# A change to a kernel

A Trainium2 kernel in raw Bass. Each change is traced through the code before it is run; then its result is given, and at the end why.

## The inputs

From the reference program:

~~~python
D_MODEL = 1024
BATCH = 1
SEQ = 512
DEPTH = 1
A_HEADS = 8
A_HEAD_DIM = 64
A_WIDTH = A_HEADS * A_HEAD_DIM
MOBA_BLOCK = 256
MOBA_TOPK = 3
MOBA_QCHUNK = 32
ROPE_THETA = 10000.0
B_HEADS = 4
B_HEAD_DIM = 128
B_WIDTH = B_HEADS * B_HEAD_DIM
MLSTM_CHUNK = 64
CONV_WIDTH = 4
D_FF = ((8 * D_MODEL + 3 * 256 - 1) // (3 * 256)) * 256
NORM_EPS = 1e-6
IN_SIZES = [A_WIDTH, A_WIDTH, A_WIDTH,
            2 * B_WIDTH,
            B_WIDTH, B_WIDTH,
            B_HEADS, B_HEADS,
            D_MODEL, D_MODEL]
IN_WIDTH = sum(IN_SIZES)
IN_SPLITS = [int(s) for s in np.cumsum(IN_SIZES)[:-1]]
CHUNK = 64
QBLK = 128
A_QBLK = CHUNK
HEAD_DIM = 64
A_DIM = A_HEADS * HEAD_DIM
IDX_HEADS = 8
IDX_DIM = 64
TOPK_MAX = 256
B_HEADS_2 = 8
B_DIM = B_HEADS_2 * HEAD_DIM
C_HEADS = 4
C_HEAD_DIM = 128
C_DIM = C_HEADS * C_HEAD_DIM
N_MEM = 256
N_BRANCH = 3
D_FF_2 = ((8 * D_MODEL // 3 + 255) // 256) * 256
REL_BUCKETS = 32
REL_MAX_DIST = 128
EPS = 1e-6
N_IN = sum(SPLIT_SIZES)
def setup_inputs(seed=0):
    out = dict(first_inputs(seed))
    for name, value in second_inputs(seed + 1).items():
        if name != "x":
            out[name + "_2"] = value
    return out
def setup_inputs(seed=0):
    import zlib
    import numpy as np
    out = dict(_drawn_inputs(seed))
    spreads = {}
    factors = {'b_igate': 64.0,
     'mlstm_norm_g': 3.429,
     'b_gate_2': 8.0,
     'g_mem_2': 8.0,
     'g_mix_post_2': 3.449,
     'g_ffn_pre_2': 3.342,
     'g_ffn_post_2': 16.196,
     'rel_bias_2': 4.226}
    for name, (base, spread) in spreads.items():
        noise = np.random.default_rng([zlib.crc32(name.encode()), seed]).standard_normal(out[name].shape)
        drawn = base * np.exp(spread * noise) if base else spread * noise
        out[name] = __import__('jax').numpy.asarray(drawn.astype(out[name].dtype))
    for name, factor in factors.items():
        out[name] = (out[name] * factor).astype(out[name].dtype)
    return out
~~~

## The kernel

This version passes the check below. Parts that the changes do not touch are left out, as marked.

~~~python
from contextlib import ExitStack, contextmanager
import numpy as np
import concourse.bass as bass
from concourse import mybir
from concourse.alu_op_type import AluOpType as ALU
F32 = mybir.dt.float32
F32R = mybir.dt.float32r
BF16 = mybir.dt.bfloat16
ACT = mybir.ActivationFunctionType
AX = mybir.AxisListType
P = 128
T = 512
QT = T // P
DM = 1024
KT = DM // P
MEM = 256
FF = 2816
FT = FF // P
NHA, DA = 8, 64
NHB, DB = 4, 128
# ... lines 21 to 25 left out
DENSE_SCALE = float(np.float32(DB ** -0.5))
IW_SCALE = float(np.float32(NHA ** -0.5))
R = 3
AHEAD = R - 1
# ... lines 30 to 36 stand in the diff
UNITS = 0
for _name, _n in STAGES:
    FIRST[_name] = UNITS
    UNITS += _n
VEC = {}
# ... lines 42 to 47 left out
TAB = {}
# ... lines 49 to 63 left out
    def step(self, ins):
        self.mark(ins)
        self.eng.wait_ge(self.sem, self.value())
# ... lines 67 to 78 left out
def build(nc, stream, xT, memT, vecs, tabs, relb, outT):
    with ExitStack() as ctx, ExitStack() as work:
# ... lines 81 to 92 left out
        w_hi = fixed("w_hi", [P, R, DM], F32R)
        w_lo = fixed("w_lo", [P, R, DM], F32R)
        u_hi = fixed("u_hi", [P, KT, T], F32R)
        o3 = at("o3", [P, KT, T], F32, place[0] - KT * T * 4)
        u_lo = fixed("u_lo", [P, KT, T], F32R)
        hT = fixed("hT", [P, KT, T], F32)
        mk = fixed("mk", [P, NHB, MEM], F32)
        mv = fixed("mv", [P, MEM // P, T], F32)
# ... lines 101 to 105 left out
        small = fixed("small", [P, 16], F32)
# ... lines 107 to 110 left out
        ones = kept[:, TAB["ones"]:TAB["ones"] + P]
        negtri = kept[:, TAB["negtri"]:TAB["negtri"] + P]
        negones = kept[:, TAB["negones"]:TAB["negones"] + P]
        before = kept[:, TAB["before"]:TAB["before"] + P]
        upto = kept[:, TAB["upto"]:TAB["upto"] + P]
        def ar(name, shape, dt, kib):
            return at(name, shape, dt, arena + int(kib * K))
        tmp = [ar(f"tmp{i}", [P, T], F32, 99 + 2 * i) for i in range(6)]
# ... lines 119 to 143 left out
        bq = ar("bq", [P, 4, T], F32, 0)
        bk = ar("bk", [P, 4, T], F32, 8)
        bv = ar("bv", [P, QT, T], F32, 16)
        y2b_hi = ar("y2b_hi", [P, 4, T], F32R, 0)
        y2b_lo = ar("y2b_lo", [P, 4, T], F32R, 8)
        aq = ar("aq", [P, 4, T], F32, 24)
        ak = ar("ak", [P, 4, T], F32, 32)
        av = ar("av", [P, QT, T], F32, 40)
        y2a_hi = ar("y2a_hi", [P, 4, T], F32R, 24)
        y2a_lo = ar("y2a_lo", [P, 4, T], F32R, 32)
        cq = ar("cq", [P, 4, T], F32, 48)
        y2c_hi = ar("y2c_hi", [P, 4, T], F32R, 48)
        y2c_lo = ar("y2c_lo", [P, 4, T], F32R, 56)
        iq = ar("iq", [P, 4, T], F32, 64)
# ... lines 158 to 165 left out
        bias = ar("bias", [P, NHA, T], F32, 83)
        st = [ar(f"st{i}", [P, T], F32, 64 + 2 * i) for i in range(4)]
        m2_hi = ar("m2_hi", [P, KT, T], F32R, 83)
# ... lines 169 to 174 stand in the diff
        buckets = ar("buckets", [32, 640], F32, 60)
        relb_in = ar("relb_in", [32, NHA], F32, 63)
        gvals = ar("gvals", [NHA, 640], F32, 64)
        ps = ctx.enter_context(nc.psum_tensor("ps", [P, 8, T], F32))
# ... lines 179 to 182 left out
        lo_ready = sem("lo_ready")
        w_used = sem("w_used")
        bank_free = [sem(f"bank_free{b}") for b in range(8)]
        loads = {n: sem(f"ld_{n}") for n in ("x", "mem", "vec", "kept", "masks", "rope", "bias_in", "g1", "g2", "bias", "ikdup")}
        dve_step = sem("dve_step")
        act_step = sem("act_step")
# ... lines 189 to 191 left out
        def named(n):
            if n not in nsem:
                nsem[n] = sem(n)
            return nsem[n]
# ... lines 196 to 199 left out
        def of_norm(name, kind, value):
            before_it = NORMS.index(name) * PER_NORM[kind] if kind in PER_NORM else SPLITS.index(name) * KT
            return named("norm_" + kind), before_it + value
        A_STEPS = [(h, t) for h in range(NHA) for t in range(QT)]
        C_STEPS = [(h, t) for h in range(NHB) for t in range(QT)]
# ... lines 205 to 239 left out
        def _(pool):
# ... lines 241 to 245 left out
            for t in range(UNITS // R * R, UNITS):
                pool.wait_ge(hi_ready, t + 1)
                pool.tensor_tensor(w_lo[:, t % R], w_raw[:, t % R], w_hi[:, t % R].bitcast(F32), ALU.subtract)\
                    .then_inc(lo_ready, 1)
        @block.tensor
        def _(pe):
            uses = [Tally(pe, bank_free[b]) for b in range(8)]
            mine = Tally(pe, pe_step)
            def acquire(b):
                v = uses[b].value()
                if not (isinstance(v, int) and v == 0):
                    pe.wait_ge(bank_free[b], v)
                uses[b].use()
            def split_mm(out, wh, wl, xh, xl, start, stop):
# ... lines 260 to 275 stand in the diff
                if q % 4 == 0:
                    pe.wait_ge(lo_ready, t + 1)
                    acquire(b)
                for k in range(2 * (q % 4), 2 * (q % 4) + 2):
                    c = slice(k * P, k * P + P)
                    m = split_mm(ps[:, b, :], w_hi[:, t % R, c], w_lo[:, t % R, c], u_hi[:, k], u_lo[:, k],
# ... lines 282 to 288 stand in the diff
                        if j == 0 and k2 == 0:
                            acquire(b)
                        k = 2 * j + k2
                        m = split_mm(ps[:, b, :], xh[:, k, i * P:i * P + P], xl[:, k, i * P:i * P + P],
                                     w_hi[:, t % R, k2 * T:k2 * T + T], w_lo[:, t % R, k2 * T:k2 * T + T],
                                     k == 0, k == KT - 1)
                m.then_inc(w_used, 1)
            def up_unit(t, slot, yh, yl, base=2):
                pe.wait_ge(lo_ready, t + 1)
                for n2 in range(2):
                    acquire(base + n2)
                    for k in range(4):
                        c = slice((4 * n2 + k) * P, (4 * n2 + k + 1) * P)
                        m = split_mm(ps[:, base + n2, :], w_hi[:, slot, c], w_lo[:, slot, c], yh[:, k], yl[:, k],
                                     k == 0, k == 3)
# ... lines 304 to 318 stand in the diff
                        for j in range(turn):
# ... lines 320 to 341 stand in the diff
                        def dyn(side, j=j):
# ... lines 343 to 348 stand in the diff
                pe.wait_ge(*of_norm(name, "acc", 1))
                pe.matmul(ps[:, 2, 0:n], ones, tmp_acc(name), start=True, stop=True).then_inc(named("norm_ms"), 1)
            def settle(banks):
# ... lines 352 to 358 stand in the diff
                settle([2, 3, 4, 5])
                for i in range(n + 4):
# ... lines 361 to 379 left out
                    if i < n:
# ... lines 381 to 383 left out
                        m = pe.matmul(ps[:, 2 + i % 2, 0:nk], head_q(h, t), head_k(h, nk), start=True, stop=not adds)
                        for j, (c0, c1, add) in enumerate(adds):
                            m = pe.matmul(ps[:, 2 + i % 2, c0:c1], identb[:, :], add, start=False,
# ... lines 387 to 393 stand in the diff
                return 6 + (h // 2) % 2, 64 * (h % 2), 64 * (h % 2) + 64
# ... lines 395 to 397 left out
                return lambda h, nk: x[64 * (h % 2):64 * (h % 2) + 64, h // 2, 0:nk]
# ... lines 399 to 404 stand in the diff
            acquire(5)
# ... lines 406 to 413 stand in the diff
            tokens("vb", [2, 3, 4, 5], u_hi, u_lo)
# ... lines 415 to 418 left out
            pe.wait_ge(loads["rope"], 64)
# ... lines 420 to 430 left out
            acquire(2)
            for t in range(QT):
# ... lines 433 to 438 stand in the diff
                  .then_inc(named("bc_negm"), 1)
                acquire(6)
# ... lines 441 to 443 left out
                for i in range(QT + 1):
# ... lines 445 to 452 left out
                    if i >= 1:
# ... lines 454 to 460 left out
                        pe.matmul(ps[:, 5, j * P:T], ones, x, start=j == 0, stop=j == QT - 1)\
# ... lines 462 to 472 stand in the diff
                [(consts, 3), (named("rope_done"), 8), (named("va_copied"), 4)], "gate1b")
# ... lines 474 to 478 left out
                up_unit(u + j, (u + j) % R, yh, yl, 2 * (j % 2))
# ... lines 480 to 487 stand in the diff
            tiles("iq", 4, u_hi, u_lo, ready=("n_mix2", "lo"))
            tiles("ikw", 1, u_hi, u_lo)
# ... lines 490 to 496 left out
            pe.wait_ge(loads["ikdup"], 16)
            for s, (t, h) in enumerate(I_STEPS):
                b = 2 + s % 4
                acquire(b)
# ... lines 501 to 524 stand in the diff
                    acquire(b)
                    r = slice(64 * (h % 2), 64 * (h % 2) + 64)
# ... lines 527 to 548 stand in the diff
                        acquire(bo)
# ... lines 550 to 568 left out
            with repeat(pe, 4, [(uses[b], 2) for b in range(4)]) as i:
                for j, kind in enumerate("ggbggc"):
                    t, slot = i * 6 + (u + j), (u + j) % R
                    if kind == "g":
                        tile_unit(t, slot, j % 3, u_hi, u_lo)
                    else:
                        up_unit(t, slot, *((y2b_hi, y2b_lo) if kind == "b" else (y2c_hi, y2c_lo)))
            tiles_loop("out2", 8, m2_hi, m2_lo, ready=named("m2_lo_done"))
# ... lines 577 to 584 stand in the diff
        def _(act):
            own = Tally(act, act_step)
# ... lines 587 to 590 left out
            def feed(t, slot, turn):
                act.wait_ge(landed[slot], 16 * turn + 16)
                if not (isinstance(t, int) and t < R):
                    act.wait_ge(w_used, t - (R - 1))
                act.activation(w_hi[:, slot], w_raw[:, slot], ACT.Copy).then_inc(hi_ready, 1)
            def feed_after(t):
                if t + AHEAD < UNITS:
                    feed(t + AHEAD, (t + AHEAD) % R, (t + AHEAD) // R)
# ... lines 599 to 601 left out
            def norm_act(name, src, n):
                for k in range(KT):
                    square(name, src, n, k)
                root(name, n)
            def square(name, src, n, k):
                if k == 0:
                    own.step(act.activation(tmp[2][:, 0:n], src(k), ACT.Square))
                    act.sem_inc(named("norm_sq"), 1)
                else:
                    if k >= 3:
                        act.wait_ge(*of_norm(name, "add", k - 2))
                    act.activation(tmp[k % 2][:, 0:n], src(k), ACT.Square).then_inc(named("norm_sq"), 1)
            def root(name, n):
                act.wait_ge(*of_norm(name, "ms", 1))
                own.step(act.activation(tmp[3][:, 0:n], ps[:, 2, 0:n], ACT.Ln, scale=1.0 / DM, bias=small[:, 8:9]))
                act.sem_inc(bank_free[2], 1)
# ... lines 618 to 625 stand in the diff
                    feed_after(t)
                    act.wait_ge(w_used, t + 1)
                    b = (j + off) % 2
                    own.step(act.activation(dst(j), ps[:, b, 0:cols], func, scale=scale))
                    act.sem_inc(bank_free[b], 1)
                    act.sem_inc(named(name + "_copied"), 1)
            def token_copies(name, banks, dst):
                for j in range(4):
                    feed_after(FIRST[name] + j)
                act.wait_ge(w_used, FIRST[name] + 4)
                for i, b in enumerate(banks):
                    own.step(act.activation(dst[:, i], ps[:, b, :], ACT.Copy))
                    act.sem_inc(bank_free[b], 1)
                    act.sem_inc(named(name + "_copied"), 1)
# ... lines 640 to 655 left out
            def softmax_act(name, steps, keys, biased, opens_after, yhi, between=None):
                n = len(steps)
                for i in range(n + 5):
                    if between and i % 4 == 0 and i < n:
                        feed_after(FIRST[between] + i // 4)
                    s = i - 2
                    if 0 <= s < n:
                        nk = keys[steps[s][1]]
                        act.wait_ge(named(name + "_t"), s + 1)
                        if s >= 2:
                            act.wait_ge(named(name + "_av"), s - 1)
                        act.activation(probsT[s % 2][:, 0:nk], ps[:, 4 + s % 2, 0:nk], ACT.Copy)\
                           .then_inc(named(name + "_pt"), 1)
                    if i < n:
                        nk = keys[steps[i][1]]
                        c = i % 4
                        act.wait_ge(named(name + "_nb"), i + 1)
                        act.activation(probs[c][:, 0:nk], probs[c][:, 0:nk] if biased else ps[:, 2 + i % 2, 0:nk],
                                       ACT.Exp, bias=small[:, c:c + 1], scale=-1.0 if biased else 1.0,
                                       accum_out=small[:, 4 + c:5 + c]).then_inc(named(name + "_p"), 1)
                    s = i - 5
                    if s >= 0 and opens_after(*steps[s]) is not None:
                        y, b = opens_after(*steps[s])
                        act.wait_ge(named(name + "_av"), s + 1)
                        act.activation(yhi[:, y], ps[:, b, :], ACT.Copy).then_inc(named(name + "_yhi"), 1)
            def pair_end(h, t):
                return (h // 2, 6 + (h // 2) % 2) if h % 2 == 1 and t == QT - 1 else None
            def head_end(h, t):
# ... lines 684 to 688 left out
            act.wait_ge(loads["mem"], 16)
            norm_act("n_mem", lambda k: mem_in[:, k], MEM)
            norm_hi("n_mem", um_hi, MEM)
            act.wait_ge(loads["kept"], 16)
            act.wait_ge(loads["masks"], 16)
# ... lines 694 to 711 stand in the diff
            t = FIRST["gif"]
            feed_after(t)
            act.wait_ge(w_used, t + 1)
            own.step(act.activation(rows[:, 0, :], ps[0:4, 0, :], ACT.Copy))
            own.step(act.activation(rows[:, 1, :], ps[32:36, 0, :], ACT.Copy))
            act.sem_inc(bank_free[0], 1)
            act.sem_inc(named("rows_in"), 1)
            for j in range(8):
                t = FIRST["qkb"] + j
                feed_after(t)
                if j == 0:
                    act.wait_ge(named("rows_abs"), 1)
                    own.step(act.activation(rows[:, 2, :], rows[:, 2, :], ACT.Exp))
                    act.activation(rows[:, 2, :], rows[:, 2, :], ACT.Ln, bias=1.0).then_inc(named("rows_ln"), 1)
# ... lines 726 to 739 left out
            for j in range(8):
# ... lines 741 to 747 left out
                own.step(act.activation(tmp[j % 2][:, :], ps[:, j % 2, :], ACT.Copy,
                                        scale=DA ** -0.5 if j < 4 else 1.0))
# ... lines 750 to 756 left out
            for h in range(NHB):
# ... lines 758 to 761 left out
                act.sem_inc(bank_free[6], 1)
                for i in range(QT):
# ... lines 764 to 766 left out
                    if i % 3 == 0:
                        feed_after(FIRST["gate1a"] + 2 * h + i // 3)
# ... lines 769 to 776 stand in the diff
            act.wait_ge(named("yb_done"), 4)
            softmax_act("moba", A_STEPS, KEYS, False, pair_end, ya_hi, "gate1b")
# ... lines 779 to 788 left out
            def merge_act():
                u = FIRST["up2a"]
                sigmoids()
                for j in range(4):
                    feed_after(u + j)
                    for k in (2 * j, 2 * j + 1):
                        act.wait_ge(named("gate2a_copied"), k + 1)
                        act.activation(g2a[:, k], g2a[:, k], ACT.Sigmoid,
                                       bias=vec[:, VEC["bg"] + k:VEC["bg"] + k + 1]).then_inc(named("gate2a"), 1)
# ... lines 798 to 860 left out
            act.dma_start(bias[:, :, :], bass.AP(g_rep.tensor, 127, [[NHA * 640 - 1, P], [640, NHA], [1, T]]))\
               .then_inc(loads["bias"], 16)
# ... lines 863 to 865 left out
            act.wait_ge(w_used, t + 1)
            own.step(act.activation(ik[0:64, :], ps[0:64, 0, :], ACT.Copy))
            act.dma_start(ik[64:128, :], ik[0:64, :]).then_inc(loads["ikdup"], 16)
            own.step(act.activation(iwt[:, :], ps[64:64 + NHA, 0, :], ACT.Copy))
            act.sem_inc(bank_free[0], 1)
            act.sem_inc(named("iwt_done"), 1)
            act.sem_inc(named("iq_copied"), 1)
            act.wait_ge(named("iw_ps"), 1)
# ... lines 874 to 880 stand in the diff
                own.step(act.activation(tmp[2 + s % 2][:, 0:KEYS[t]], ps[:, 2 + s % 4, 0:KEYS[t]], ACT.Relu,
# ... lines 882 to 898 stand in the diff
                                            scale=DA ** -0.5 if q < 4 else 1.0))
                    act.sem_inc(bank_free[b], 1)
# ... lines 901 to 903 left out
                if s < n:
# ... lines 905 to 907 left out
                    own.step(act.activation(st[0][:, 0:w], st[0][:, 0:w], ACT.Exp))
# ... lines 909 to 916 stand in the diff
                    if j >= 2:
                        act.wait_ge(named("sb_av"), j - 1)
# ... lines 919 to 926 stand in the diff
                        act.activation(y2b_hi[:, h // 2], ps[:, pair_bank(h), :], ACT.Copy).then_inc(named("sb_yhi"), 1)
# ... lines 928 to 942 left out
        def _(dve):
            own = Tally(dve, dve_step)
# ... lines 945 to 955 left out
            def norm_split(name, gain, src, n, hi, lo):
                dve.wait_ge(*of_norm(name, "rs", 1))
                def low(k):
                    dve.wait_ge(*of_norm(name, "hi", k + 1))
                    step(dve.tensor_tensor(lo[:, k], tmp[4 + k % 2][:, 0:n], hi[:, k].bitcast(F32), ALU.subtract))
                    dve.sem_inc(named("norm_lo"), 1)
                for k in range(KT):
                    step(dve.scalar_tensor_tensor(out=tmp[4 + k % 2][:, 0:n], in0=src(k), scalar=v(gain, k),
                                                  in1=tmp[3][:, 0:n], op0=ALU.mult, op1=ALU.mult))
                    dve.sem_inc(named("norm_u"), 1)
# ... lines 966 to 981 stand in the diff
                        c = i % 4
                        src = ps[:, 2 + i % 2, 0:nk]
                        nb = small[:, c:c + 1]
                        dve.wait_ge(named(name + "_s"), i + 1)
                        if i >= 4:
                            dve.wait_ge(named(name + "_t"), i - 3)
                        if biased:
                            m = dve.tensor_tensor_reduce(probs[c][:, 0:nk], src, bias[:, h, T - nk:T], -1.0, 3.0e38,
                                                         ALU.add, ALU.min, nb)
                        else:
                            m = dve.tensor_reduce(nb, src, AX.X, ALU.max, negate=True)
                        m.then_inc(named(name + "_nb"), 1)
                    s = i - 1
                    if 0 <= s < n:
                        c, nk = s % 4, keys[steps[s][1]]
                        dve.wait_ge(named(name + "_p"), s + 1)
                        step(dve.reciprocal(small[:, 9 + c:10 + c], small[:, 4 + c:5 + c]))
                        dve.tensor_scalar(probs[c][:, 0:nk], probs[c][:, 0:nk], small[:, 9 + c:10 + c], None,
                                          ALU.mult).then_inc(named(name + "_pn"), 1)
                    s = i - 6
                    if s >= 0 and opens_after(*steps[s]) is not None:
                        y, b = opens_after(*steps[s])
                        dve.wait_ge(named(name + "_yhi"), y + 1)
                        step(dve.tensor_tensor(ylo[:, y], ps[:, b, :], yhi[:, y].bitcast(F32), ALU.subtract))
                        dve.sem_inc(bank_free[b], 1)
                        dve.sem_inc(named(name + "_y"), 1)
            def pair_end(h, t):
                return (h // 2, pair_bank(h)) if h % 2 == 1 and t == QT - 1 else None
            def head_end(h, t):
# ... lines 1011 to 1017 left out
            dve.sem_inc(named("n_mem_done"), 1)
# ... lines 1019 to 1135 left out
            def merge_dve():
# ... lines 1137 to 1144 left out
                made = Tally(dve, named("merge2_ge"))
                dve.sem_inc(named("merge2_gused"), 2)
                with repeat(dve, 4, [(own, 12), (made, 4)]) as i:
                    for br in range(2):
                        made.use()
                        made.use()
                        dve.wait_ge(named("merge2_ge"), made.value())
                        dve.wait_ge(w_used, i * 6 + (u + 3 * br + 3))
                        for g in range(2):
                            acc = tmp[2 + g][:, :].unsqueeze(1)
                            step(dve.tensor_tensor(tmp[4][:, :], ps[:, 2 + g, :], tmp[g][:, :], ALU.mult))
                            dve.sem_inc(bank_free[2 + g], 1)
                            before_it = g2a[:, bass.ds(i * 2 + g, 1)] if br == 0 else acc
                            step(dve.tensor_tensor(acc, before_it, tmp[4][:, :].unsqueeze(1), ALU.add))
                            dve.sem_inc(named("merge2_gused"), 1)
# ... lines 1160 to 1166 stand in the diff
                dve.sem_inc(bank_free[j % 2], 1)
# ... lines 1168 to 1172 left out
            def ffn_dve(name):
                u, per = FIRST[name], 2 * R
                made = Tally(dve, named(name + "_e"))
                dve.sem_inc(named(name + "_eused"), 1)
                def pair(t, k):
                    made.use()
                    dve.wait_ge(named(name + "_e"), made.value())
# ... lines 1180 to 1234 left out
            for t in range(1, QT):
# ... lines 1236 to 1239 left out
                    step(dve.match_replace(w, top8[:, :], w, TAKEN))
# ... lines 1241 to 1253 stand in the diff
                    z = ps[:, 2 + s % 4, 0:w]
# ... lines 1255 to 1263 stand in the diff
                    dve.sem_inc(named("sb_abs"), 1)
                    dve.wait_ge(named("sb_ln"), s + 1)
                    step(dve.tensor_tensor(sp[:, 0:w], sp[:, 0:w], st[1][:, 0:w], ALU.add))
# ... lines 1267 to 1281 stand in the diff
                        dve.wait_ge(named("sb_yhi"), y + 1)
                        step(dve.tensor_tensor(y2b_lo[:, y], ps[:, pair_bank(h), :], y2b_hi[:, y].bitcast(F32),
                                               ALU.subtract))
                        dve.sem_inc(bank_free[pair_bank(h)], 1)
                        dve.sem_inc(named("sb_y"), 1)
            dve.wait_ge(loads["bias"], 16)
            softmax_dve("dsa", A_STEPS, KEYS, True, pair_end, y2a_hi, y2a_lo, "gate2a", lambda k: g2a[:, k])
            merge_dve()
            for j in range(KT):
                dve.wait_ge(w_used, FIRST["out2"] + j + 1)
                step(dve.tensor_copy(o2[:, j], ps[:, j % 2, :]))
                dve.sem_inc(bank_free[j % 2], 1)
# ... lines 1294 to 1348 left out
        both = np.stack([k_tiles(w[:, :FF]), k_tiles(w[:, FF:])], 1)
        return both.reshape(2 * FT, P, DM)
    s = {
        "mk": [k_tiles(cols(kv, 0, 512))], "mv": [k_pairs(cols(kv, 512, 512))],
        "gif": [k_tiles(padded((0, cols(w1, 3584, 4)), (32, cols(w1, 3588, 4))))],
# ... lines 1354 to 1360 left out
        "iq": [k_tiles(cols(w2, 1536, 512))], "ikw": [k_tiles(padded((0, cols(w2, 2048, 72))))],
        "cq": [k_tiles(cols(w2, 3656, 512))], "bv": [k_pairs(cols(w2, 3144, 512))],
        "bq": [k_tiles(cols(w2, 2120, 512))], "bk": [k_tiles(cols(w2, 2632, 512))],
        "av": [k_pairs(cols(w2, 1024, 512))], "aq": [k_tiles(cols(w2, 0, 512))],
        "ak": [k_tiles(cols(w2, 512, 512))],
# ... lines 1366 to 1443 left out
~~~

## The check

Each version is built for the chip and then run in the instruction-level simulator with its race detector on. The run must end, and the outputs must be finite and agree with the reference within bounds. A version can fail by a data race, a semaphore race, a deadlock, NaN or inf, wrong values, a read of memory that it has not written, or a refusal by the build. The simulator fills memory that was never written with NaN and refuses most reads of bytes that still belong to an earlier tile.

## Change 1, to the kernel above

~~~diff
--- before.py
+++ after.py
@@ -30,7 +30,7 @@
 STAGES = [
     ("mk", 4), ("mv", 4), ("gif", 1), ("qkb", 8), ("vb", 4), ("ob", 4), ("va", 4), ("qa", 4), ("ka", 4),
     ("gate1a", 8), ("gate1b", 8), ("up1", 8), ("out1", 8), ("ffn1", 44), ("down1a", 11), ("down1b", 11),
-    ("iq", 4), ("ikw", 1), ("cq", 4), ("bv", 4), ("bq", 4), ("bk", 4), ("av", 4), ("aq", 4), ("ak", 4),
+    ("iq", 4), ("ikw", 1), ("cq", 4), ("bv", 4), ("av", 4), ("bq", 4), ("bk", 4), ("aq", 4), ("ak", 4),
     ("gate2a", 8), ("up2a", 4), ("merge2", 24), ("out2", 8), ("ffn2", 44), ("down2a", 11), ("down2b", 11),
 ]
 FIRST = {}
@@ -169,6 +169,8 @@
         m2_lo = ar("m2_lo", [P, KT, T], F32R, 64)
         g2a = ar("g2a", [P, KT, T], F32, 64)
         o2 = ar("o2", [P, KT, T], F32, 0)
+        soft = [st[2], st[3], tmp[4], tmp[5]]
+        sums = [tmp[2], tmp[3], ar("sum2", [P, T], F32, 74), ar("sum3", [P, T], F32, 76)]
         zero_l = ar("zero_l", [P, P], BF16, 72)
         zero_r = ar("zero_r", [P, T], BF16, 73)
         tab_in = ar("tab_in", [P, 2 * P], F32, 96)
@@ -260,16 +262,27 @@
                 pe.matmul(out, wh, xh, start=start, stop=False)
                 pe.matmul(out, wh, xl, start=False, stop=False)
                 return pe.matmul(out, wl, xh, start=False, stop=stop)
-            def tile_unit(t, slot, b, xh, xl, n=T, ready=None):
+            def tile_unit(t, slot, b, xh, xl, n=T):
                 pe.wait_ge(lo_ready, t + 1)
                 acquire(b)
                 for k in range(KT):
-                    if ready is not None:
-                        pe.wait_ge(*(of_norm(*ready, k + 1) if isinstance(ready, tuple) else (ready, k + 1)))
                     c = slice(k * P, k * P + P)
                     m = split_mm(ps[:, b, 0:n], w_hi[:, slot, c], w_lo[:, slot, c], xh[:, k], xl[:, k],
                                  k == 0, k == KT - 1)
                 m.then_inc(w_used, 1)
+            def two_units(t, xh, xl, n, ready):
+                pe.wait_ge(lo_ready, t + 2)
+                acquire(0)
+                acquire(1)
+                for k in range(KT):
+                    pe.wait_ge(*(of_norm(*ready, k + 1) if isinstance(ready, tuple) else (ready, k + 1)))
+                    c = slice(k * P, k * P + P)
+                    for j in range(2):
+                        slot = (t + j) % R
+                        m = split_mm(ps[:, j, 0:n], w_hi[:, slot, c], w_lo[:, slot, c], xh[:, k], xl[:, k],
+                                     k == 0, k == KT - 1)
+                        if k == KT - 1:
+                            m.then_inc(w_used, 1)
             def quarter(name, q, off=0):
                 t = FIRST[name] + q // 4
                 b = (q // 4 + off) % 2
@@ -282,7 +295,7 @@
                                  k == 0, k == KT - 1)
                 if q % 4 == 3:
                     m.then_inc(w_used, 1)
-            def token_unit(t, j, banks, xh, xl, ready=None):
+            def token_unit(t, j, banks, xh, xl):
                 pe.wait_ge(lo_ready, t + 1)
                 for k2 in range(2):
                     for i, b in enumerate(banks):
@@ -304,15 +317,18 @@
                 m.then_inc(w_used, 1)
             def tiles(name, n, xh, xl, cols=T, ready=None):
                 u = FIRST[name]
-                for j in range(n):
-                    tile_unit(u + j, (u + j) % R, j % 2, xh, xl, cols, ready if j == 0 else None)
+                if ready:
+                    two_units(u, xh, xl, cols, ready)
+                for j in range(2 if ready else 0, n):
+                    tile_unit(u + j, (u + j) % R, j % 2, xh, xl, cols)
             def tokens(name, banks, xh, xl):
                 for j in range(4):
                     token_unit(FIRST[name] + j, j, banks, xh, xl)
-            def tiles_loop(name, n, xh, xl, ready=None):
+            def tiles_loop(name, n, xh, xl, ready):
                 u, turn = FIRST[name], 2 * R
-                for j in range(turn):
-                    tile_unit(u + j, (u + j) % R, j % 2, xh, xl, T, ready if j == 0 else None)
+                two_units(u, xh, xl, T, ready)
+                for j in range(2, turn):
+                    tile_unit(u + j, (u + j) % R, j % 2, xh, xl)
                 turns = n // turn
                 if turns > 1:
                     with repeat(pe, turns - 1, [(uses[0], turn // 2), (uses[1], turn // 2)]) as i:
@@ -320,22 +336,26 @@
                             tile_unit(i * turn + (u + turn + j), (u + j) % R, j % 2, xh, xl)
                 for j in range(turns * turn, n):
                     tile_unit(u + j, (u + j) % R, j % 2, xh, xl)
-            def down(name, banks):
+            def down(name, banks, made=None):
                 u = FIRST[name]
                 def unit(t, slot, xh, xl, first=False, last=False):
                     pe.wait_ge(lo_ready, t + 1)
-                    for k2 in range(2):
-                        for n, b in enumerate(banks):
-                            if first and k2 == 0:
-                                acquire(b)
-                            c = slice(k2 * T + n * P, k2 * T + n * P + P)
-                            m = split_mm(ps[:, b, :], w_hi[:, slot, c], w_lo[:, slot, c], xh(k2), xl(k2),
-                                         first and k2 == 0, last and k2 == 1)
-                            if last and k2 == 1 and n < 3:
-                                m.then_inc(named(name), 1)
+                    order = [(n, k2) for n in range(4) for k2 in range(2)] if last else \
+                        [(n, k2) for k2 in range(2) for n in range(4)]
+                    for n, k2 in order:
+                        b = banks[n]
+                        if first and k2 == 0:
+                            acquire(b)
+                        c = slice(k2 * T + n * P, k2 * T + n * P + P)
+                        m = split_mm(ps[:, b, :], w_hi[:, slot, c], w_lo[:, slot, c], xh(k2), xl(k2),
+                                     first and k2 == 0, last and k2 == 1)
+                        if last and k2 == 1 and n < 3:
+                            m.then_inc(named(name), 1)
                     m.then_inc(w_used, 1)
                 def sides(k):
                     return (lambda k2: a_hi[:, k + k2]), (lambda k2: a_lo[:, k + k2])
+                if made:
+                    pe.wait_ge(made, FT - 2)
                 unit(u, u % R, *sides(0), first=True)
                 with pe.Fori(0, 3) as i:
                     for j in range(R):
@@ -343,6 +363,8 @@
                             return lambda k2: side[:, bass.ds(i * (2 * R) + (2 * (1 + j) + k2), 1)]\
                                 .rearrange("p a n -> p (a n)")
                         unit(i * R + (u + 1 + j), (u + 1 + j) % R, dyn(a_hi), dyn(a_lo))
+                if made:
+                    pe.wait_ge(made, FT)
                 unit(u + 10, (u + 10) % R, *sides(20), last=True)
             def norm(name, n):
                 acquire(2)
@@ -352,7 +374,7 @@
                 for b in banks:
                     if uses[b].value():
                         pe.wait_ge(bank_free[b], uses[b].value())
-            def softmax_attention(name, steps, head_q, head_k, keys, values, extra, out_of, opens, ready, between=None):
+            def softmax_attention(name, steps, head_q, head_k, keys, values, extra, out_of, opens, ready, between=None, off=0):
                 n = len(steps)
                 for s, v in ready:
                     pe.wait_ge(s, v)
@@ -387,7 +409,7 @@
                                           stop=j == len(adds) - 1)
                         m.then_inc(named(name + "_s"), 1)
                         if between:
-                            quarter(between, i)
+                            quarter(between, i, off)
             def tmp_acc(name):
                 return tmp[2][:, 0:MEM] if name == "n_mem" else tmp[2][:, :]
             def pair_rows(h):
@@ -399,6 +421,7 @@
             pe.wait_ge(loads["kept"], 16)
             norm("n_mem", MEM)
             tiles("mk", 4, um_hi, um_lo, MEM, ready=("n_mem", "lo"))
+            norm("n_mix", T)
             tokens("mv", [2, 3], um_hi, um_lo)
             pe.wait_ge(loads["bias_in"], 32)
             acquire(4)
@@ -406,8 +429,8 @@
             pe.matmul(ps[0:NHA, 4, 0:320], relb_in[:, :], buckets[:, 0:320], start=True, stop=True)
             pe.matmul(ps[0:NHA, 5, 0:320], relb_in[:, :], buckets[:, 320:640], start=True, stop=True)\
               .then_inc(named("g_ps"), 1)
-            norm("n_mix", T)
-            tiles("gif", 1, u_hi, u_lo, ready=("n_mix", "lo"))
+            pe.wait_ge(*of_norm("n_mix", "lo", KT))
+            tiles("gif", 1, u_hi, u_lo)
             u = FIRST["qkb"]
             for j in range(8):
                 tile_unit(u + j, (u + j) % R, (j + 1) % 2, u_hi, u_lo)
@@ -433,6 +456,10 @@
                 m = pe.matmul(ps[:, 2, NHB * t:NHB * t + NHB], rows[:, 3, t * P:t * P + P], ident[0:4, 0:4],
                               start=True, stop=True)
             m.then_inc(named("acol_ps"), 1)
+            def mean_square(h):
+                pe.wait_ge(named("ml_sq"), h + 1)
+                acquire(5)
+                pe.matmul(ps[:, 5, :], ones, tmp[1][:, :], start=True, stop=True).then_inc(named("ml_ms"), 1)
             for h in range(NHB):
                 acquire(7)
                 pe.matmul(ps[:, 7, :], sel[:, h * P:h * P + P], rows[:, 5, :], start=True, stop=True)\
@@ -462,11 +489,11 @@
                           .then_inc(named("ml_nd"), 1)
                     if i < QT:
                         quarter("gate1a", 8 * h + 1 + i)
+                    if i == 0 and h >= 1:
+                        mean_square(h - 1)
                 for q in range(QT + 1, 8):
                     quarter("gate1a", 8 * h + q)
-                pe.wait_ge(named("ml_sq"), h + 1)
-                acquire(6)
-                pe.matmul(ps[:, 6, :], ones, tmp[1][:, :], start=True, stop=True).then_inc(named("ml_ms"), 1)
+            mean_square(NHB - 1)
             softmax_attention(
                 "moba", A_STEPS, hq(qa), hk(ka), KEYS, lambda h, kb: va[:, kb, h * DA:h * DA + DA],
                 lambda t: [(t * P, t * P + P, maska[:, :])], pair_rows, lambda h, t: h % 2 == 0 and t == 0,
@@ -480,8 +507,7 @@
             tiles_loop("out1", 8, m1_hi, m1_lo, ready=named("m1_lo_done"))
             norm("n_ffn", T)
             tiles_loop("ffn1", 44, u_hi, u_lo, ready=("n_ffn", "lo"))
-            pe.wait_ge(named("ffn1_a"), FT)
-            down("down1a", [2, 3, 4, 5])
+            down("down1a", [2, 3, 4, 5], named("ffn1_a"))
             down("down1b", [6, 7, 0, 1])
             norm("n_fin", T)
             norm("n_mix2", T)
@@ -501,24 +527,24 @@
                 r = slice(64 * (h % 2), 64 * (h % 2) + 64)
                 pe.matmul(ps[:, b, 0:KEYS[t]], iq[r, h // 2, t * P:t * P + P], ik[r, 0:KEYS[t]],
                           start=True, stop=True).then_inc(named("ix_s"), 1)
-            for name, off in (("cq", 1), ("bv", None), ("bq", 1), ("bk", 1), ("av", None)):
-                if off is None:
-                    tokens(name, [2, 3, 4, 5], u_hi, u_lo)
-                else:
-                    for j in range(4):
-                        t = FIRST[name] + j
-                        tile_unit(t, t % R, (j + off) % 2, u_hi, u_lo)
+                if s < 16:
+                    quarter("cq", s, 1)
+            tokens("bv", [2, 3, 4, 5], u_hi, u_lo)
+            tokens("av", [2, 3, 4, 5], u_hi, u_lo)
+            for j in range(4):
+                t = FIRST["bq"] + j
+                tile_unit(t, t % R, (j + 1) % 2, u_hi, u_lo)
             softmax_attention(
                 "mem", C_STEPS, lambda h, t: cq[:, h, t * P:t * P + P], lambda h, nk: mk[:, h, 0:nk],
                 [MEM] * QT, lambda h, kb: mv[:, kb, h * DB:h * DB + DB], lambda t: [],
                 lambda h: (6 + h % 2, 0, P), lambda h, t: t == 0,
-                [(named("cq_copied"), 4), (named("mk_copied"), 4), (named("mv_copied"), 2)])
+                [(named("cq_copied"), 4), (named("mk_copied"), 4), (named("mv_copied"), 2)], "bk", 1)
             pe.wait_ge(named("bq_copied"), 4)
             pe.wait_ge(named("bk_copied"), 4)
             pe.wait_ge(named("bv_copied"), 4)
             pe.wait_ge(named("zeros"), 2)
             n = len(B_STEPS)
-            for s in range(n + 2):
+            for s in range(n + 3):
                 if s < n:
                     h, i = B_STEPS[s]
                     b = 2 + s % 4
@@ -527,22 +553,22 @@
                     pe.matmul(ps[:, b, 0:T - i * P], bk[r, h // 2, i * P:i * P + P], bq[r, h // 2, i * P:T],
                               start=True, stop=True).then_inc(named("sb_z"), 1)
                     quarter("aq" if s < 16 else "ak", s % 16, 1)
-                if 1 <= s <= n:
-                    j = s - 1
+                if 2 <= s < n + 2:
+                    j = s - 2
                     h, i = B_STEPS[j]
                     b = 2 + j % 4
                     w = T - i * P
                     pe.wait_ge(named("sb_sp"), j + 1)
-                    pe.matmul(ps[:, b, 0:w], negtri, st[2 + j % 2][:, 0:w], start=False, stop=False,
+                    pe.matmul(ps[:, b, 0:w], negtri, soft[j % 4][:, 0:w], start=False, stop=False,
                               skip_group_check=True)
                     if i < QT - 1:
                         pe.wait_ge(named("sb_acc"), 3 * h + (QT - 1 - i))
-                        pe.matmul(ps[:, b, P:w], negones, tmp[2 + i % 2][:, (i + 1) * P:T], start=False, stop=False,
+                        pe.matmul(ps[:, b, P:w], negones, sums[(3 * h + QT - 2 - i) % 4][:, (i + 1) * P:T], start=False, stop=False,
                                   skip_group_check=True)
                     pe.matmul(ps[:, b, 0:P], identb[:, :], maskb[:, :], start=False, stop=True,
                               skip_group_check=True).then_inc(named("sb_e"), 1)
-                if s >= 2:
-                    j = s - 2
+                if s >= 3:
+                    j = s - 3
                     h, i = B_STEPS[j]
                     bo, p0, p1 = pair_rows(h)
                     if h % 2 == 0 and i == QT - 1:
@@ -577,8 +603,7 @@
             norm("n_post2", T)
             norm("n_ffn2", T)
             tiles_loop("ffn2", 44, u_hi, u_lo, ready=("n_ffn2", "lo"))
-            pe.wait_ge(named("ffn2_a"), FT)
-            down("down2a", [2, 3, 4, 5])
+            down("down2a", [2, 3, 4, 5], named("ffn2_a"))
             down("down2b", [6, 7, 0, 1])
             norm("n_fpost2", T)
         @block.scalar
@@ -618,8 +643,10 @@
                 act.activation(tmp[3][:, 0:n], tmp[3][:, 0:n], ACT.Exp, scale=-0.5).then_inc(named("norm_rs"), 1)
             def norm_hi(name, dst, n):
                 for k in range(KT):
-                    act.wait_ge(*of_norm(name, "u", k + 1))
-                    act.activation(dst[:, k], tmp[4 + k % 2][:, 0:n], ACT.Copy).then_inc(named("norm_hi"), 1)
+                    norm_hi_tile(name, dst, n, k)
+            def norm_hi_tile(name, dst, n, k):
+                act.wait_ge(*of_norm(name, "u", k + 1))
+                act.activation(dst[:, k], tmp[4 + k % 2][:, 0:n], ACT.Copy).then_inc(named("norm_hi"), 1)
             def copies(name, n, dst, off=0, scale=1.0, cols=T, func=ACT.Copy):
                 for j in range(n):
                     t = FIRST[name] + j
@@ -694,18 +721,36 @@
             act.activation(identb[:, :], ident, ACT.Copy).then_inc(consts, 1)
             act.activation(maska[:, :], tab_in[:, 0:P], ACT.Copy).then_inc(consts, 1)
             act.activation(maskb[:, :], tab_in[:, P:2 * P], ACT.Copy).then_inc(consts, 1)
-            copies("mk", 4, lambda j: mk[:, j, :], cols=MEM)
-            token_copies("mv", [2, 3], mv)
+            next_square = 0
+            for j in range(4):
+                t = FIRST["mk"] + j
+                feed_after(t)
+                act.wait_ge(w_used, t + 1)
+                own.step(act.activation(mk[:, j, :], ps[:, j % 2, 0:MEM], ACT.Copy))
+                act.sem_inc(bank_free[j % 2], 1)
+                act.sem_inc(named("mk_copied"), 1)
+                if j == 0:
+                    act.wait_ge(loads["x"], 16)
+                    act.wait_ge(named("n_mem_done"), 1)
+                while next_square < min(KT, 3 * j + 2):
+                    square("n_mix", lambda k: hT[:, k], T, next_square)
+                    next_square += 1
+            root("n_mix", T)
+            for j in range(4):
+                feed_after(FIRST["mv"] + j)
+                for k in (2 * j, 2 * j + 1):
+                    norm_hi_tile("n_mix", u_hi, T, k)
+            act.wait_ge(w_used, FIRST["mv"] + 4)
+            for i, b in enumerate((2, 3)):
+                own.step(act.activation(mv[:, i], ps[:, b, :], ACT.Copy))
+                act.sem_inc(bank_free[b], 1)
+                act.sem_inc(named("mv_copied"), 1)
             act.wait_ge(named("g_ps"), 1)
             own.step(act.activation(gvals[:, 0:320], ps[0:NHA, 4, 0:320], ACT.Copy))
             act.sem_inc(bank_free[4], 1)
             own.step(act.activation(gvals[:, 320:640], ps[0:NHA, 5, 0:320], ACT.Copy))
             act.sem_inc(bank_free[5], 1)
             act.dma_start(g_one.rearrange("(h m) -> h m", h=NHA), gvals[:, :]).then_inc(loads["g1"], 16)
-            act.wait_ge(loads["x"], 16)
-            act.wait_ge(named("n_mem_done"), 1)
-            norm_act("n_mix", lambda k: hT[:, k], T)
-            norm_hi("n_mix", u_hi, T)
             act.wait_ge(loads["g1"], 16)
             act.dma_start(g_rep.rearrange("(p m) -> p m", p=P),
                           g_one.rearrange("(a m) -> a m", a=1).broadcast_to([P, NHA * 640])).then_inc(loads["g2"], 16)
@@ -769,8 +814,8 @@
                 act.wait_ge(named("ml_h"), h + 1)
                 act.activation(tmp[1][:, :], tmp[2][:, :], ACT.Square).then_inc(named("ml_sq"), 1)
                 act.wait_ge(named("ml_ms"), h + 1)
-                own.step(act.activation(tmp[3][:, :], ps[:, 6, :], ACT.Ln, scale=1.0 / DB, bias=small[:, 8:9]))
-                act.sem_inc(bank_free[6], 1)
+                own.step(act.activation(tmp[3][:, :], ps[:, 5, :], ACT.Ln, scale=1.0 / DB, bias=small[:, 8:9]))
+                act.sem_inc(bank_free[5], 1)
                 act.activation(tmp[3][:, :], tmp[3][:, :], ACT.Exp, scale=-0.5).then_inc(named("ml_rs"), 1)
                 act.wait_ge(named("ml_y"), h + 1)
                 act.activation(yb_hi[:, h], tmp[2][:, :], ACT.Copy).then_inc(named("yb_hi"), 1)
@@ -874,7 +919,17 @@
             own.step(act.activation(iws[:, :], ps[:, 6, 0:QT * NHA], ACT.Copy, scale=IW_SCALE))
             act.sem_inc(bank_free[6], 1)
             act.sem_inc(named("iws_done"), 1)
+            def cq_copy(j):
+                act.wait_ge(w_used, FIRST["cq"] + j + 1)
+                b = (j + 1) % 2
+                own.step(act.activation(cq[:, j, :], ps[:, b, :], ACT.Copy, scale=DENSE_SCALE))
+                act.sem_inc(bank_free[b], 1)
+                act.sem_inc(named("cq_copied"), 1)
             for s, (t, h) in enumerate(I_STEPS):
+                if s % 4 == 0 and s < 16:
+                    feed_after(FIRST["cq"] + s // 4)
+                if s % 4 == 2 and 4 < s < 20:
+                    cq_copy(s // 4 - 1)
                 act.wait_ge(named("ix_s"), s + 1)
                 if s >= 2:
                     act.wait_ge(named("ix_w"), s - 1)
@@ -882,17 +937,15 @@
                                         scale=DA ** -0.5))
                 act.sem_inc(bank_free[2 + s % 4], 1)
                 act.sem_inc(named("ix_r"), 1)
-            copies("cq", 4, lambda j: cq[:, j, :], 1, scale=DENSE_SCALE)
             token_copies("bv", [2, 3, 4, 5], bv)
+            token_copies("av", [2, 3, 4, 5], av)
             copies("bq", 4, lambda j: bq[:, j, :], 1, scale=DA ** -0.5)
-            copies("bk", 4, lambda j: bk[:, j, :], 1)
-            token_copies("av", [2, 3, 4, 5], av)
-            softmax_act("mem", C_STEPS, [MEM] * QT, False, head_end, y2c_hi)
+            softmax_act("mem", C_STEPS, [MEM] * QT, False, head_end, y2c_hi, "bk")
             act.wait_ge(named("mem_y"), 4)
             n = len(B_STEPS)
-            for s in range(n + 2):
+            for s in range(n + 3):
                 q = s // 4 - 1
-                if s % 4 == 1 and q >= 0:
+                if s % 4 == 1 and 0 <= q < 8:
                     act.wait_ge(w_used, FIRST["aq"] + q + 1)
                     b = (q + 1) % 2
                     own.step(act.activation((aq if q < 4 else ak)[:, q % 4, :], ps[:, b, :], ACT.Copy,
@@ -909,8 +962,8 @@
                     if s >= 1:
                         act.wait_ge(named("sb_sp"), s)
                     act.activation(st[1][:, 0:w], st[0][:, 0:w], ACT.Ln, bias=1.0).then_inc(named("sb_ln"), 1)
-                if 1 <= s <= n:
-                    j = s - 1
+                if 2 <= s < n + 2:
+                    j = s - 2
                     h, i = B_STEPS[j]
                     w = T - i * P
                     act.wait_ge(named("sb_e"), j + 1)
@@ -919,8 +972,8 @@
                     own.step(act.activation(tmp[j % 2][:, 0:w], ps[:, 2 + j % 4, 0:w], ACT.Exp))
                     act.sem_inc(bank_free[2 + j % 4], 1)
                     act.sem_inc(named("sb_a"), 1)
-                if s >= 2:
-                    j = s - 2
+                if s >= 3:
+                    j = s - 3
                     h, i = B_STEPS[j]
                     if h % 2 == 1 and i == 0:
                         act.wait_ge(named("sb_av"), j + 1)
@@ -966,16 +1019,16 @@
                     if k >= 1:
                         low(k - 1)
                 low(KT - 1)
-            def filled(name, k, kept_at):
+            def filled(name, k, kept_at, off=0):
                 dve.wait_ge(w_used, FIRST[name] + k + 1)
-                step(dve.tensor_copy(kept_at(k), ps[:, k % 2, :]))
-                dve.sem_inc(bank_free[k % 2], 1)
+                step(dve.tensor_copy(kept_at(k), ps[:, (k + off) % 2, :]))
+                dve.sem_inc(bank_free[(k + off) % 2], 1)
                 dve.sem_inc(named(name + "_copied"), 1)
-            def softmax_dve(name, steps, keys, biased, opens_after, yhi, ylo, between=None, kept_at=None):
+            def softmax_dve(name, steps, keys, biased, opens_after, yhi, ylo, between=None, kept_at=None, off=0):
                 n = len(steps)
                 for i in range(n + 6):
                     if between and i % 4 == 1 and 1 < i < n + 4:
-                        filled(between, i // 4 - 1, kept_at)
+                        filled(between, i // 4 - 1, kept_at, off)
                     if i < n:
                         h, t = steps[i]
                         nk = keys[t]
@@ -1160,7 +1213,7 @@
                     for g in range(2):
                         split_up(tmp[2 + g][:, :].unsqueeze(1), m2_hi[:, bass.ds(i * 2 + g, 1)],
                                  m2_lo[:, bass.ds(i * 2 + g, 1)])
-                dve.sem_inc(named("m2_lo_done"), KT)
+                        dve.sem_inc(named("m2_lo_done"), 1)
             for j in range(KT):
                 dve.wait_ge(w_used, FIRST["out1"] + j + 1)
                 step(dve.tensor_tensor(hT[:, j], ps[:, j % 2, :], hT[:, j], ALU.add))
@@ -1241,13 +1294,13 @@
                 step(dve.tensor_scalar(pick[:, MOFF[t]:MOFF[t] + KEYS[t]], w, TAKEN, MASKED,
                                        ALU.not_equal, ALU.mult))
                 dve.sem_inc(named("picked"), 1)
-            softmax_dve("mem", C_STEPS, [MEM] * QT, False, head_end, y2c_hi, y2c_lo)
+            softmax_dve("mem", C_STEPS, [MEM] * QT, False, head_end, y2c_hi, y2c_lo, "bk", lambda k: bk[:, k], 1)
             step(dve.memset(zero_l[:, :], 0.0))
             dve.sem_inc(named("zeros"), 1)
             step(dve.memset(zero_r[:, :], 0.0))
             dve.sem_inc(named("zeros"), 1)
             n = len(B_STEPS)
-            for s in range(n + 2):
+            for s in range(n + 3):
                 if s < n:
                     h, i = B_STEPS[s]
                     w = T - i * P
@@ -1255,9 +1308,9 @@
                     dve.wait_ge(named("sb_z"), s + 1)
                     if s >= 1:
                         dve.wait_ge(named("sb_ln"), s)
-                    sp = st[2 + s % 2]
-                    if s >= 2:
-                        dve.wait_ge(named("sb_e"), s - 1)
+                    sp = soft[s % 4]
+                    if s >= 4:
+                        dve.wait_ge(named("sb_e"), s - 3)
                     step(dve.tensor_scalar(sp[:, 0:w], z, 0.0, None, ALU.max))
                     step(dve.scalar_tensor_tensor(out=st[0][:, 0:w], in0=sp[:, 0:w], scalar=-2.0, in1=z,
                                                   op0=ALU.mult, op1=ALU.add))
@@ -1267,15 +1320,14 @@
                     step(dve.tensor_tensor(sp[:, 0:P], sp[:, 0:P], before, ALU.mult))
                     dve.sem_inc(named("sb_sp"), 1)
                     if i > 0:
-                        new, old = tmp[2 + (i - 1) % 2], tmp[2 + i % 2]
-                        if s >= 1:
-                            dve.wait_ge(named("sb_e"), s)
+                        c = 3 * h + QT - 1 - i
+                        new, old = sums[c % 4], sums[(c - 1) % 4]
                         if i < QT - 1:
                             step(dve.tensor_tensor(new[:, (i + 1) * P:T], old[:, (i + 1) * P:T], sp[:, P:w], ALU.add))
                         step(dve.tensor_copy(new[:, i * P:(i + 1) * P], sp[:, 0:P]))
                         dve.sem_inc(named("sb_acc"), 1)
-                if s >= 2:
-                    j = s - 2
+                if s >= 3:
+                    j = s - 3
                     h, i = B_STEPS[j]
                     if h % 2 == 1 and i == 0:
                         y = h // 2
~~~

### Trace

1. Hunks in order.
- STAGES: `av` moves ahead of `bq`, `bk`.
- `soft` (st[2], st[3], tmp[4], tmp[5]) and `sums` (tmp[2], tmp[3], arena 74 and 76 KiB) are new.
- `two_units` runs two weight units on banks 0 and 1; `tile_unit` and `token_unit` lose `ready`; `tiles` and `tiles_loop` call the new function.
- `down` waits for `made` in two parts and reorders its last unit.
- `softmax_attention` gains `off`.
- `norm("n_mix")` moves ahead of `mv` on PE; ACT interleaves its squares with the `mk` copies.
- `mean_square` moves to bank 5 and one head later.
- `cq` runs as quarters inside the index loop; `av` follows `bv`; `bk` runs inside `mem`, copied by DVE.
- The B loop is one stage deeper on PE, ACT and DVE.
- `m2_lo_done` is incremented per tile.

2. `two_units`: does `lo_ready, t + 2` ask for a unit that is not fed? `feed_after(t-1)` feeds t+1, and that feed waits only for `w_used` at t-1, a finished earlier unit. Units t and t+1 hold two different slots of R=3. The last matmul of each increments `w_used`, in PE order. For `mk` the widths are 0:256 in banks 0 and 1, so the two accumulation groups never share a zero region. `lo` at k+1 implies `hi`, because `low(k)` waits for it. The build-up by k is the same sum as before.

3. `n_mix` moved. ACT at j=0 copies mk 0, waits for `loads["x"]` and `n_mem_done`, and squares k=0,1; at j=1 k=2..4; at j=2 k=5..7; at j=3 none. `square` with k>=3 waits for DVE add k-2 only. `root` waits for `ms`, which PE issues after the four mk units; those need bank 0 and 1 copies already issued by ACT. `root` frees bank 2 before `mv` acquires it. `norm_hi_tile` alternates with feeds: the feed of mv+2+j waits for `w_used` mv+j, and PE's mv units need no n_mix split. So no cycle there. `tmp` reuse from n_mem is covered by `n_mem_done`. PE still waits for `lo` KT before `gif`. The DVE lines between the norms are left out; the printed waits introduce nothing that reverses their norm order.

4. `down`: the first unit reads a tiles 0,1; the loop's highest index is 2*6 + 2*(1+2) + 1 = 19. FT-2 = 20 completed tiles cover 0..19, and the last unit reads 20,21 after FT. The increments of `ffn1_a` are left out; the old final count FT over 22 pairs agrees with one per tile. In the last unit, bank n gets k2=0 then k2=1, and the named increment still occurs in order 0,1,2, with `w_used` after bank 3.

5. `mean_square(h-1)`: PE now issues head h's bank 7 and bank 6 broadcasts and its i=0 work first. Can ACT of head h-1, waiting for `ml_ms`, block these? Bank 6 of h-1 is freed near the beginning of ACT's head, before this wait. Old bank 6 had two uses per head and two ACT increments; now bank 6 has one and bank 5 gets the moved increment, so the tallies agree. tmp[1] is stable until ACT receives `ml_ms`. The gate1a quarter at head h needs bank 0 back from unit 2h-2; its releasing lines and the line acquiring bank 5 for the denominator are left out. The printed `start=j == 0` under `if i >= 1` puts the denominator's first write after the i=0 mean square. No printed line closes a cycle; this remains an uncertainty.

6. `cq` in the index loop. PE quarter 3 at s=3 completes unit 0; ACT copies at s=6,10,14,18. Unit 2 starts at s=8 on bank 1, released by ACT at s=6; unit 3 at s=12 on bank 0, released at s=10. Feeds at s=0,4,8,12 supply cq+2, cq+3, bv, bv+1; the one at s=4 waits for `w_used` cq+1, reached by PE at s=3. The length of `I_STEPS` is left out; `for t in range(1, QT)` with eight heads would give 24, enough for s=18. cq sits at 48..56 KiB, iq at 64..72, so the early copy does not touch iq.

7. `bv`, `av`: both take banks 2..5, the second waiting for the first's copies; ACT does them in the same order and STAGES agrees. `bk`: PE quarters i=0..15 on banks 1,0,1,0; DVE `filled` at i=5,9,13,17 gives k=0..3 on (k+1)%2. Unit 2 at i=8 needs bank 1, released at DVE i=5. ACT feeds bk+2 through aq+1. PE still waits for `bk_copied` 4, now a DVE count. Scale is 1.0 as before.

8. B loop, `soft`. At s>=4 DVE waits for `sb_e` s-3, which means PE steps 0..s-4 are finished: exactly the previous owner of soft[s%4]. At s=4 this is step 0; at s=31, step 27.

9. `sums`: the wait `sb_e` s was removed. Is an old slot still being read? c = 3h+k at step 4h+k. For h=1,k=0 (s=4,c=3) slot 3 is new. For s=5,c=4 slot 0 held c=0, read by PE step 1 = s-4, done. For s=6,c=5 slot 1 held c=1, read by step 2 = s-4, done. For h=2,k=0 (s=8,c=6) slot 2 held c=2, read by step 3 = s-5, done. PE reads index 3h+2-i: i=2 gives 3h, i=0 gives 3h+2, matching the writes; `sb_acc` 3h+(3-i) is the matching count. Every reuse is covered by the soft wait.

10. B loop, order. PE at s acquires the bank of step s-4, whose Exp ACT issues at its iteration s-2 after `sb_e`, issued by PE at s-2. ACT's Exp j waits for `sb_av` j-1, issued by PE at iteration j+1. At ACT iteration j+3, `sb_av` j+1 comes from PE iteration j+3, needing `sb_a` from ACT j+2 and `sb_sp` of step j+1. All waits point backwards. The last s is 34; the copy at s=33 is q=7, and q<8 holds.

11. Addresses: zero_r is 1 KiB at 73..74, sum2 74..76, sum3 76..78, before g2a's 64..80 is filled. The left-out declarations cannot be checked, but g2a is written over the same span after B.

12. `m2_lo_done`: 4 trips by 2 gives 8 = KT, in k order, after each `split_up`; PE reads slice k while later slices are written. g2a shares the span, but slice k is replaced only by its own result.

13. Riskiest is the dropped `sb_e` wait on `sums`, closed by `dve.wait_ge(named("sb_e"), s - 3)` with four slots. The residual doubt is a deadlock around `mean_square`, through unprinted releases. The forecast is that it passes.

Verdict before the run: it passes the check (chance of passing: 77 in 100).

### Result

The version passed the check.

## Why change 1 passed

A near version failed with a data race:

~~~text
PsumBankConflict: PSUM bank conflict (core 0): PE WRITE(ps) and the earlier Activation READ(ps) both use PSUM bank 0, partitions 0-31, and nothing orders them: the earlier instruction is Activation instruction #474 and engine PE is only synchronized with Activation instructions through #473.
Prior Instruction I-7854 : ACT Activation wait:S[w_used]>=154 out=[dt.float32@bq_114_set+512:[[2048, 128], [1, 512]]] in=[dt.float32@ps_set:[[4096, 128], [1, 512]], 0, 0.125, 0] func=ActivationFunctionType.Copy  update:S[act_step]++1
[cut]
~~~

From that version to this one:

~~~diff
--- before.py
+++ after.py
@@ -938,5 +938,4 @@
                 act.sem_inc(bank_free[2 + s % 4], 1)
                 act.sem_inc(named("ix_r"), 1)
-            cq_copy(3)
             token_copies("bv", [2, 3, 4, 5], bv)
             token_copies("av", [2, 3, 4, 5], av)
~~~

The easiest break is in the bank 0 and 1 releases, now that `cq` is copied inside the index loop. `if s % 4 == 2 and 4 < s < 20:` calls `cq_copy(s // 4 - 1)` at s = 6, 10, 14, 18, so j = 0..3: each of the four `cq` units gets exactly one copy and one `bank_free` increment.

The near version added `cq_copy(3)` after the loop. Its `w_used` wait already holds, so it re-copies bank (3+1)%2 = 0 and increments `bank_free[0]` for a use PE never made. From then on, PE's tally lags by one. The message fits: STAGES puts `bq` at unit 152, so the copy with `w_used>=154`, scale 0.125 and `+512` is `bq` tile 1, in bank 0. The write it meets is likely `bq` unit 3, also in bank (3+1)%2 = 0. Its `acquire(0)` is met by the surplus increment, so PE stands synchronized only through #473, not #474.

The deciding rule comes from the code: one release per `acquire`. The Trainium skill's PSUM page says two engines on one bank and quadrant at once collide on the chip, a run not made here.

The four-slot `soft` and `sums` are kept by `dve.wait_ge(named("sb_e"), s - 3)`.

The trace in hindsight. The forecast was right. Step 6 decided it: copies at s=6,10,14,18 cover j=0..3, once each, though it never said that a surplus release would let PE into bank 0 early. Step 13 instead named the `sums` wait as riskiest; steps 8 and 9 close that correctly. Recounted, no step's conclusion is false; step 2 says the feed "waits only for `w_used`", but `feed` also waits for `landed[slot]`. Step 6 guessed the left-out `I_STEPS` length as 24; the pass is consistent with the at least 19 needed for `cq_copied` to reach 4. Step 5 left a deadlock doubt around `mean_square` on left-out releases, step 4 took the left-out `ffn1_a` increments on trust, and step 11 left the hidden declarations unchecked; the simulator pass settles these for the simulated schedule, not the chip.

To carry over. When a separate copy loop is folded into another loop, count its releases per PSUM bank against the acquires, including any call left after the loop: one surplus increment lets a later acquire pass before its own read is done.
